# A change to a kernel

A Trainium2 kernel in raw Bass. Each change is traced through the code before it is run; then its result is given, and at the end why.

## The inputs

From the reference program:

~~~python
D_MODEL = 1024
BATCH = 1
SEQ = 512
DEPTH = 2
N_EVEN = (DEPTH + 1) // 2
N_ODD = DEPTH // 2
S5_WIDTH = D_MODEL // 2
S5_GROUP = 16
S5_GROUPS = S5_WIDTH // S5_GROUP
S5_STATE = 64
S5_DT_MIN = 1e-3
S5_DT_MAX = 1e-1
CONV_WIDTH = D_MODEL // 2
CONV_K = 31
MIX_IN = S5_WIDTH + 2 * CONV_WIDTH
MIX_WIDTH = S5_WIDTH + CONV_WIDTH
HEAD_DIM = 64
N_Q_HEADS = D_MODEL // HEAD_DIM
N_KV_HEADS = 2
Q_PER_KV = N_Q_HEADS // N_KV_HEADS
QKV_WIDTH = (N_Q_HEADS + 2 * N_KV_HEADS) * HEAD_DIM
WINDOW = 128
ROPE_THETA = 500000.0
ROPE_DIM = HEAD_DIM // 4
PEER_HEADS = 8
PEER_N_KEYS = 128
PEER_N_EXPERTS = PEER_N_KEYS * PEER_N_KEYS
PEER_QUERY_DIM = 256
PEER_HALF = PEER_QUERY_DIM // 2
PEER_TOPK = 16
PEER_TOKEN_BLOCK = 128
NORM_EPS = 1e-6
kernel_name = "hybrid_s5_conv_swa_peer"
~~~

The reference program's inputs, by name, type and shape:

~~~text
x: float32 [1, 512, 1024]
norm_mix: float32 [2, 1024]
norm_ffn: float32 [2, 1024]
norm_final: float32 [1024]
mix_w_in: float32 [1, 1024, 1536]
s5_lambda_re: float32 [1, 32, 64]
s5_lambda_im: float32 [1, 32, 64]
s5_log_step: float32 [1, 32]
s5_b_re: float32 [1, 32, 64, 16]
s5_b_im: float32 [1, 32, 64, 16]
s5_c_re: float32 [1, 32, 16, 64]
s5_c_im: float32 [1, 32, 16, 64]
s5_d: float32 [1, 32, 16]
s5_w_glu: float32 [1, 512, 512]
conv_dw_w: float32 [1, 31, 512]
conv_dw_b: float32 [1, 512]
conv_ln_g: float32 [1, 512]
conv_ln_b: float32 [1, 512]
mix_w_out: float32 [1, 1024, 1024]
attn_w_qkv: float32 [1, 1024, 1280]
attn_b_qkv: float32 [1, 1280]
attn_sinks: float32 [1, 16]
attn_w_o: float32 [1, 1024, 1024]
peer_w_q: float32 [2, 1024, 2048]
peer_sub_keys: float32 [2, 8, 2, 128, 128]
peer_u: float32 [2, 16384, 1024]
peer_v: float32 [2, 16384, 1024]
~~~

## The kernel

This version passes the check below. Parts that the changes do not touch are left out, as marked.

~~~python
import concourse.bass as bass
from concourse import mybir
from concourse.alu_op_type import AluOpType
from contextlib import ExitStack
import math
import numpy as np
P = 128
F32 = mybir.dt.float32
I32 = mybir.dt.int32
U32 = mybir.dt.uint32
F32R = mybir.dt.float32r
ALU = AluOpType
ACT = mybir.ActivationFunctionType
AX_X = mybir.AxisListType.X
SEQ, DM = 512, 1024
NB = SEQ // P
KD = DM // P
EPS = 1e-6
S5_W, S5_G, S5_H, S5_P = 512, 32, 16, 64
NST = S5_G * S5_P // P
UT = S5_W // P
CONV_K = 31
NH, NKV, HD, ROT = 16, 2, 64, 8
QKV = (NH + 2 * NKV) * HD
NEG = -1.0e30
PH, PK, TOPK = 8, 128, 16
# ... lines 27 to 30 left out
        self.eng, self.sem, self.n = eng, sem, 0
# ... lines 32 to 35 left out
class Sems:
    def __init__(self, nc, ctx, tag):
        self.nc, self.ctx, self.tag, self.made = nc, ctx, tag, []
    def __call__(self, name):
        s = self.nc.alloc_semaphore(self.tag + name)
        self.made.append(s)
        return s
    def block(self):
        self.ctx.callback(self.clear)
        return self.ctx.enter_context(self.nc.Block())
    def clear(self):
        self.nc.clear_and_free_semaphores(self.made)
# ... lines 48 to 87 stand in the diff
        self.squares, self.mean_ready = sem(tag + "_squares"), sem(tag + "_mean_ready")
# ... lines 89 to 115 stand in the diff
        tmp_s = work[:, 4:8, :].rearrange("p a t -> p (a t)")
        rot = work[:, 0:4, :]
        st = work[:, 4:8, :].rearrange("p (b r) t -> p b r t", b=2)
        pr = work[:, 8:16, :].rearrange("p (b r) t -> p b r t", b=2)
        diag = [sb("m0_diag", [P, 8, P], F32R), diag_lo]
        bT = sb("m0_bT", [P, 2, UT, P])
        cT = sb("m0_cT", [P, 2, NST, 32])
        cc = sb("m0_cc", [P, 3, NST, 32])
        sp = sb("m0_sp", [P, 3, NST])
        pv = sb("m0_pv", [P, 40, NST])
        pw = sb("m0_pw", [P, 2, 9, NST])
        dcol = sb("m0_dcol", [P, 4, UT])
# ... lines 128 to 134 stand in the diff
        s_win = [sem(f"weight_tile{i}_loaded") for i in range(4)]
        s_wuse = sem("weight_tiles_used")
# ... lines 137 to 150 left out
        s_pd, s_pp = sem("products_by_dve"), sem("products_by_pool")
# ... lines 152 to 154 left out
        s_yd, s_yg = sem("y_with_skip_ready"), sem("y_gelu_ready")
# ... lines 156 to 159 left out
        s_mean, s_cen, s_sq = sem("mean_ready"), sem("centred_ready"), sem("centred_squared")
        s_var, s_vr, s_sd, s_rs, s_yn = sem("var_ready"), sem("var_eps_ready"), sem("std_ready"), sem("rstd_ready"), sem("ln_scaled")
        s_lnout = sem("conv_branch_ready")
# ... lines 163 to 176 stand in the diff
            dve.scalar_tensor_tensor(yg[:, c, :], uT[:, c, :], dcol[:, 0, c:c + 1], bank[4 + c % 2][:, :],
# ... lines 178 to 200 stand in the diff
            pool.iota(iota[:, :], pattern=[[1, TOPK]], base=0, channel_multiplier=0,
                      allow_small_or_imprecise_dtypes=True).then_inc(s_iota, 1)
# ... lines 203 to 236 left out
            pool.wait_ge(s_z, NZ)
# ... lines 238 to 240 left out
            for k in range(NST):
                make_diag(min(8 * (k + 1), UT * CONV_K))
                pool.wait_ge(s_state, 2 * (k + 1))
                if k >= 2:
                    pool.wait_ge(s_cmm, k - 1)
                pool.tensor_tensor(pr[:, k % 2, 1, :], st[:, k % 2, 0, :], es[:, k, :], ALU.mult).then_inc(s_pp, 1)
# ... lines 247 to 253 stand in the diff
            for n in range(UT):
                act.wait_ge(s_z, n + 1)
                act.copy(uT[:, n, :], bank[n % 4][:, :]).then_inc(s_zact, 1)
            for i in range(UT):
                act.wait_ge(s_z, 4 + 2 * i + 1)
                if i >= 2:
                    act.wait_ge(s_zdve, i - 1)
                act.activation(gsg[:, i % 2, :], bank[(4 + 2 * i) % 4][:, :], ACT.Sigmoid).then_inc(s_zact, 1)
            for i in range(UT):
                act.wait_ge(s_tap, CONV_K * (i + 1))
                act.activation(cv[:, i, :], bank[6][:, :], ACT.Identity, bias=dcol[:, 1, i:i + 1]).then_inc(s_cv, 1)
                act.wait_ge(s_yd, i + 1)
                act.activation(yg[:, i, :], yg[:, i, :], ACT.Gelu).then_inc(s_yg, 1)
            for i in range(UT):
                act.wait_ge(s_cen, i + 1)
                act.activation(rot[:, i, :], cv[:, i, :], ACT.Square).then_inc(s_sq, 1)
            for i in range(UT):
                act.wait_ge(s_glu, i + 1)
                if i >= 2:
                    act.wait_ge(s_sout, i - 1)
                act.activation(gsg[:, i % 2, :], bank[i % 4][:, :], ACT.Sigmoid).then_inc(s_gs, 1)
            act.wait_ge(s_vr, 1)
            act.activation(st[:, 0, 0, :], st[:, 0, 1, :], ACT.Sqrt).then_inc(s_sd, 1)
            for i in range(UT):
# ... lines 278 to 283 stand in the diff
            def V(i):
                return pv[:, i, :]
# ... lines 286 to 310 left out
            ts(V(10), V(9), 1.0 / (2 * math.pi), MAGIC, ALU.mult, ALU.add)
# ... lines 312 to 314 left out
            c3 = 2 * math.pi - c1 - c2
            stt(V(12), V(11), -c1, V(9), ALU.mult, ALU.add)
# ... lines 317 to 323 stand in the diff
            ts(pw[:, 1, 0, :], V(20), 1.0, None, ALU.mult)
            for j in range(8):
# ... lines 326 to 329 left out
            dve.memset(ec[:, :, 0:1], 1.0).then_inc(s_first, 1)
            dve.memset(es[:, :, 0:1], 0.0).then_inc(s_first, 1)
            dve.sem_inc(s_pow, 1)
# ... lines 333 to 421 left out
            for i in range(UT):
                dve.tensor_tensor(cv[:, i, :], cv[:, i, :], bank[6][:, :], ALU.subtract).then_inc(s_cen, 1)
            for i in range(UT):
                dve.wait_ge(s_gs, i + 1)
                dve.tensor_tensor(hT[:, i, :], yg[:, i, :], gsg[:, i % 2, :], ALU.mult).then_inc(s_sout, 1)
            dve.wait_ge(s_var, 1)
            dve.tensor_scalar(st[:, 0, 1, :], bank[7][:, :], EPS, None, ALU.add).then_inc(s_vr, 1)
            dve.wait_ge(s_sd, 1)
            dve.reciprocal(st[:, 1, 0, :], st[:, 0, 0, :]).then_inc(s_rs, 1)
            dve.wait_ge(s_rs, 1)
            for i in range(UT):
                dve.tensor_tensor(cv[:, i, :], cv[:, i, :], st[:, 1, 0, :], ALU.mult).then_inc(s_yn, 1)
            for n in range(2 * NB):
                dve.wait_ge(s_o, n + 1)
# ... lines 436 to 445 stand in the diff
                if n >= 4:
                    m = n - 4
                    if m < 4:
                        pe.wait_ge(s_zact, m + 1)
                    elif m % 2 == 0:
# ... lines 451 to 454 left out
                for k in range(KD):
                    mm = pe.matmul(bank[n % 4][:, :], w[:, k, :], hT[:, k, :], start=(k == 0), stop=(k == KD - 1))
                mm.then_inc(s_z, 1)
# ... lines 458 to 485 left out
            for k in range(NST):
                if k + 1 < NST:
                    inputs(k + 1)
                while taps < min(8 * (k + 1), UT * CONV_K):
# ... lines 490 to 495 left out
                    for w, v in ((0, 0), (1, 0), (0, 1)):
                        mm = pe.matmul(bank[6][:, :], diag[w][:, taps % 8, :], vpad[v][:, i, j:j + SEQ],
# ... lines 498 to 505 left out
            for i in range(UT):
                mm = pe.matmul(bank[6][:, :], ones[:, :], cv[:, i, :], start=(i == 0), stop=(i == UT - 1))
            mm.then_inc(s_mean, 1)
            pe.wait_ge(s_yg, UT)
            for q in range(2):
                pe.wait_ge(s_win[(NZ + q) % 4], 16 * ((NZ + q) // 4 + 1))
            for i in range(UT):
                for k in range(UT):
                    w = wring[:, (NZ + k // 2) % 4, :].rearrange("p (k c) -> p k c", k=2)[:, k % 2, i * P:(i + 1) * P]
                    mm = pe.matmul(bank[i][:, :], w, yg[:, k, :], start=(k == 0), stop=(k == UT - 1))
                mm.then_inc(s_glu, 1)
            for i in range(UT):
# ... lines 518 to 540 stand in the diff
        def sb(name, shape, dt=F32):
            return ctx.enter_context(nc.sbuf_tensor(tag + name, shape, dt))
# ... lines 543 to 552 stand in the diff
        urow, vrow = sb("urow", [P, R, DM]), sb("vrow", [P, R, DM])
        diag = two("diag", [P, TOPK, P])
        sc2 = sb("sc2", [P, 2, PK])
        tops, topi = sb("tops", [P, 2, TOPK]), sb("topi", [P, 2, TOPK], U32)
        topf = sb("topf", [P, 2, TOPK])
        cand, cand2 = sb("cand", [P, TOPK, TOPK]), sb("cand2", [P, TOPK, TOPK])
        best, bestc = two("best", [P, TOPK]), sb("bestc", [P, TOPK], U32)
# ... lines 560 to 565 left out
        bankA = ctx.enter_context(nc.psum_tensor(tag + "psA", [P, SEQ], F32))
        bankB = ctx.enter_context(nc.psum_tensor(tag + "psB", [P, SEQ], F32))
        hp = ctx.enter_context(nc.psum_tensor(tag + "hp", [P, DM], F32))
        acc = [ctx.enter_context(nc.psum_tensor(f"{tag}acc{p}", [P, DM], F32)) for p in range(2)]
        tp = [bankA[:, :].rearrange("p (a b) -> p a b", a=4), bankB[:, :].rearrange("p (a b) -> p a b", a=4)]
        s_wqfree = sem("wq_buffers_used")
        s_wq = [sem(f"wq{c}_loaded") for c in range(2)]
        s_keys = [sem(f"keys{c}_loaded") for c in range(2)]
        s_q, s_qT = sem("query_tile_done"), sem("query_tile_taken")
        s_sd, s_S = sem("score_tile_done"), sem("score_tile_taken")
# ... lines 576 to 581 left out
        s_gelu, s_w = sem("gelu_ready"), sem("weights_ready")
        s_dgfree, s_dg = sem("diagonal_buffers_free"), sem("diagonals_ready")
# ... lines 584 to 592 stand in the diff
        keys_d = D["keysT"][layer].rearrange("n p c -> (n p) c")
        def held(eng, name, s, value):
            eng.wait_ge(s, value)
            eng.sem_inc(s_tick[name], 1)
        block = sem.block()
        @block.sync
        def _(sp):
# ... lines 600 to 612 stand in the diff
                held(pool, "pool", free, value)
                pool.indirect_dma_start(slots[:, k % R, :], None, table,
                                        bass.IndirectOffsetOnAxis(ap=ids[p][:, k:k + 1], axis=0))\
                    .then_inc(landed[k % R], 16)
            def step(v, b, more):
                p = b % 2
                if more:
                    held(pool, "pool", s_idu, v + 2)
                held(pool, "pool", s_idv, v + 1)
                for k in range(TOPK):
                    if more:
                        rows(1 - p, k, urow, s_ufree, s_ug, idu, utab, 16 * v + 16 + k + 1)
                    rows(p, k, vrow, s_vfree, s_vg, idv, vtab, 16 * v + k + 1)
            pool.wait_ge(s_idu, 1)
            for k in range(TOPK):
                rows(0, k, urow, s_ufree, s_ug, idu, utab, k + 1)
            with pool.Fori(0, PH - 1) as hd:
                for b in range(NB):
                    step(4 * hd + b, b, True)
            for b in range(NB):
                step(4 * (PH - 1) + b, b, b < NB - 1)
        @block.scalar
        def _(act):
# ... lines 636 to 638 left out
            def exponents(v, p):
                held(act, "act", s_best, v + 1)
                act.activation(e[p][:, :], best[p][:, :], ACT.Exp, bias=negm[p][:, 0:1],
                               accum_out=esum[p][:, 0:1]).then_inc(s_exp, 1)
            def take_queries(t, c):
                held(act, "act", s_q, t + 1)
                act.copy(qT[c][:, :], bankA[:, :]).then_inc(s_qT, 1)
            def weights(v, p):
# ... lines 647 to 650 left out
                for k in range(TOPK):
                    act.activation(diag[p][:, k, :], ident[:, :], ACT.Copy, scale=w[p][:, k:k + 1]).then_inc(s_dg, 1)
            def step(hd, b, last):
                v, p = 4 * hd + b, b % 2
                if not (last and b == NB - 1):
                    stage_h(v + 1, (b + 1) % NB)
                if not (last and b >= NB - 2):
                    exponents(v + 2, p)
                if b < 2 and not last:
# ... lines 660 to 668 stand in the diff
            weights(0, 0)
            with act.Fori(0, PH - 1) as hd:
                for b in range(NB):
# ... lines 672 to 677 stand in the diff
            def both(f):
                for c in range(2):
# ... lines 680 to 682 left out
            def take_scores(head):
                held(dve, "dve", s_sd, 2 * head + 2)
                for c, bank in enumerate((bankB, bankA)):
                    dve.tensor_copy(S[:, :, c, :], bank[:, :].rearrange("p (b k) -> p b k", b=NB)).then_inc(s_S, 1)
                held(dve, "dve", s_S, 2 * head + 2)
# ... lines 688 to 721 left out
            def dots(v, p):
# ... lines 723 to 732 left out
                dve.sem_inc(s_w, 1)
            def step(hd, b, last):
# ... lines 735 to 739 left out
                if b == 2 and not last:
                    take_scores(hd + 1)
                if not (last and b >= NB - 2):
                    route(p, (b + 2) % NB)
                if not (last and b == NB - 1):
                    dots(v + 1, 1 - p)
# ... lines 746 to 756 stand in the diff
            with dve.Fori(0, PH - 1) as hd:
                for b in range(NB):
                    step(hd, b, False)
            for b in range(NB):
# ... lines 761 to 771 stand in the diff
                mm.then_inc(s_q, 1)
            def scores(head, c):
                pe.wait_ge(s_keys[c], 16 * (head + 1))
                pe.wait_ge(s_qT, 2 * head + c + 1)
                for b in range(NB):
                    mm = pe.matmul((bankB, bankA)[c][:, b * PK:(b + 1) * PK], qT[c][:, b * P:(b + 1) * P],
                                   keys[c][:, :], start=True, stop=True, skip_group_check=True)
                mm.then_inc(s_sd, 1)
            def release(head, c):
                pe.wait_ge(s_sd, 2 * head + c + 1)
                pe.sem_inc(s_wqfree, 1)
            def step(hd, b, last):
                v, p = 4 * hd + b, b % 2
                if b == 0 and not last:
                    queries(hd + 1, 0)
                if b == 1 and not last:
                    scores(hd + 1, 0)
                    queries(hd + 1, 1)
                pe.wait_ge(s_accfree, v + 1)
# ... lines 791 to 796 stand in the diff
                        mm = pe.matmul(acc[p][:, half * 512:(half + 1) * 512], diag[p][:, k, :],
                                       vrow[:, k % R, half * 512:(half + 1) * 512],
                                       start=(k == 0), stop=(k == TOPK - 1))
                    mm.then_inc(s_vfree, 1)
                pe.wait_ge(s_vfree, 16 * v + 16 + R)
                pe.sem_inc(s_acc, 1)
                pe.sem_inc(s_dgfree, 1)
# ... lines 804 to 817 stand in the diff
                for b in range(NB):
# ... lines 819 to 835 stand in the diff
        cs = sb("cos_sin", [P, 2, NB, ROT])
# ... lines 837 to 842 left out
        qT = sb("qT", [P, NB, KD, P])
        kT = sb("kT", [P, NKV, P + SEQ])
        sc, pe_ = sb("scores", [P, 2, 4, 2 * P]), sb("probs", [P, 2, 4, 2 * P])
        pT = sb("probsT", [P, 2, 8, P])
        sm = sb("softmax_cols", [P, 2, 8, 4])
# ... lines 848 to 855 stand in the diff
        s_rope = sem("block_rotated")
        s_tq, s_tqt = sem("qk_turned"), sem("qk_turned_taken")
        s_s, s_sm, s_nm = sem("scores_done"), sem("scores_masked"), sem("maximum_ready")
        s_e, s_pn = sem("exponents_ready"), sem("probs_ready")
# ... lines 860 to 886 stand in the diff
                    act.copy(qT[:, b, 4 * q:4 * q + 4, :].rearrange("p a t -> p (a t)"), B(4 + q)).then_inc(s_tqt, 1)
                act.wait_ge(s_tq, 3 * b + 3)
                act.copy(kT[:, :, P + b * P:P + (b + 1) * P],
                         B(6)[:, 0:2 * P].rearrange("p (g t) -> p g t", g=2)).then_inc(s_tqt, 1)
            def exps(n):
                act.wait_ge(s_nm, n + 1)
                if n >= 2:
                    act.wait_ge(s_tpd, n - 1)
                for j in range(4):
                    act.activation(pe_[:, n % 2, j, :], sc[:, n % 2, j, :], ACT.Exp, bias=sm[:, n % 2, 2, j:j + 1],
                                   accum_out=sm[:, n % 2, 5, j:j + 1]).then_inc(s_e, 1)
                act.activation(sm[:, n % 2, 4, :], sm[:, n % 2, 3, :], ACT.Exp).then_inc(s_e, 1)
            exps(0)
            for n in range(QUADS):
                if n + 1 < QUADS:
                    exps(n + 1)
                act.wait_ge(s_tpd, n + 1)
                if n >= 2:
                    act.wait_ge(s_pv, n - 1)
                act.copy(pT[:, n % 2, :, :].rearrange("p (a c) t -> p a (c t)", a=2), bank[2][:, :, :]).then_inc(s_tpt, 1)
                act.wait_ge(s_pv, n + 1)
# ... lines 908 to 916 stand in the diff
                for q, (c0, cn) in enumerate(PIECES):
                    m = 3 * b + q
                    dve.wait_ge(s_p, m + 1)
                    ps = B(m % 4)
                    if q < 2:
                        dve.tensor_tensor(qk[:, b, 8 * q:8 * q + 8, :].rearrange("p n d -> p (n d)"), ps,
                                          bias[:, c0:c0 + cn], ALU.add).then_inc(s_pt, 1)
                    else:
                        dve.tensor_tensor(qk[:, b, NH:, :].rearrange("p n d -> p (n d)"), ps[:, 0:P],
                                          bias[:, c0:c0 + P], ALU.add).then_inc(s_chain, 1)
                        ch.n += 1
                        dve.tensor_tensor(v[:, b + 1, :], ps[:, P:2 * P], bias[:, c0 + P:c0 + 2 * P],
                                          ALU.add).then_inc(s_pt, 1)
# ... lines 930 to 970 left out
            for n in range(2 * NB):
                dve.wait_ge(s_o, n + 1)
# ... lines 973 to 990 stand in the diff
            def turn(b):
# ... lines 992 to 994 left out
                for q in range(2):
                    for t in range(4):
                        m = 4 * q + t
                        mm = pe.transpose(B(4 + q)[:, t * P:(t + 1) * P],
                                          qk[:, b, 2 * m:2 * m + 2, :].rearrange("p n d -> p (n d)"), ident[:, :])
                    mm.then_inc(s_tq, 1)
                for t in range(NKV):
                    mm = pe.transpose(B(6)[:, t * P:(t + 1) * P], kd[:, b, t, :, :].rearrange("p n d -> p (n d)"),
# ... lines 1003 to 1009 left out
            def scores(n):
                b, quad = n // 4, n % 4
                if n == 0:
                    pe.wait_ge(s_pt, 3 * NB)
                if n % 4 == 0:
                    pe.wait_ge(s_tqt, 3 * NB if n == 0 else 3 * NB)
                if n >= 2:
                    pe.wait_ge(s_sm, n - 1)
                for j in range(4):
                    hq = 4 * quad + j
                    r, grp = 64 * (hq % 2), hq // (NH // NKV)
                    mm = pe.matmul(bank[n % 2][:, j % 2, (j // 2) * 2 * P:(j // 2 + 1) * 2 * P],
                                   qT[r:r + 64, b, hq // 2, :], kT[r:r + 64, grp, b * P:(b + 2) * P],
                                   start=True, stop=True, skip_group_check=True, tile_position=(r, 0))
                mm.then_inc(s_s, 1)
# ... lines 1025 to 1027 left out
            for n in range(QUADS):
# ... lines 1029 to 1041 left out
                for j in range(4):
                    hq = 4 * quad + j
                    r, grp = 64 * (hq % 2), hq // (NH // NKV)
                    for side in range(2):
                        mm = pe.matmul(B(6 + n % 2)[r:r + 64, (j // 2) * P:(j // 2 + 1) * P],
                                       v[:, b + side, grp * HD:(grp + 1) * HD], pT[:, n % 2, 2 * SLOT[j] + side, :],
                                       start=(side == 0), stop=(side == 1), tile_position=(0, r))
                mm.then_inc(s_pv, 1)
            pe.wait_ge(s_pvt, QUADS)
            pe.wait_ge(s_wo, 16)
            for o in range(2 * NB):
                b, half = o // 2, o % 2
                for k in range(KD):
# ... lines 1055 to 1094 stand in the diff
    a = {k: np.asarray(v) for k, v in inputs.items()}
    f = np.float32
# ... lines 1097 to 1112 left out
    cols = np.stack([tiles(a[n][0].reshape(-1), UT) for n in ("s5_d", "conv_dw_b", "conv_ln_g", "conv_ln_b")], 1)
# ... lines 1114 to 1122 left out
    D = {"w_qkv": a["attn_w_qkv"][0], "b_qkv": a["attn_b_qkv"], "sinks": a["attn_sinks"].reshape(NH // 4, 2, 2).transpose(0, 2, 1).reshape(1, NH), "w_o": a["attn_w_o"][0],
         "rope": rope, "masks": masks, "g_fin": a["norm_final"][None],
         "keysT": keysT, "w_q": w_q, "g_ffn": a["norm_ffn"], "peer_u": a["peer_u"], "peer_v": a["peer_v"],
         "x": a["x"][0], "ident": np.eye(P, dtype=f), "g_mix": a["norm_mix"],
         "s5_scal": scal, "s5_bT": bT, "s5_cT": cT, "chan_cols": cols, "conv_w": conv_w,
         "w_in": a["mix_w_in"][0], "w_glu": a["s5_w_glu"][0], "w_out": a["mix_w_out"][0]}
# ... lines 1129 to 1138 left out
~~~

## The check

Each version is built for the chip and then run in the instruction-level simulator with its race detector on. The run must end, and the outputs must be finite and agree with the reference within bounds. A version can fail by a data race, a semaphore race, a deadlock, NaN or inf, wrong values, a read of memory that it has not written, or a refusal by the build. The simulator fills memory that was never written with NaN and refuses most reads of bytes that still belong to an earlier tile.

## Change 1, to the kernel above

~~~diff
--- before.py
+++ after.py
@@ -48,40 +48,6 @@
         self.nc.all_engine_barrier()
 def bc(ap, shape):
     return ap.broadcast_to(shape)
-def norm_act(act, N):
-    act.wait_ge(N.x_loaded, N.x_loaded_at)
-    for b in range(NB):
-        act.activation(N.h[:, b, :], N.x[:, b, :], ACT.Square,
-                       accum_out=N.stat[:, b:b + 1]).then_inc(N.squares, 1)
-    act.wait_ge(N.mean_ready, 1)
-    act.activation(N.stat[:, 8:8 + NB], N.stat[:, 4:4 + NB], ACT.Sqrt).then_inc(N.root, 1)
-    for n in range(2 * NB if N.hT is not None else 0):
-        b, half = n // 2, n % 2
-        act.wait_ge(N.turned, n + 1)
-        act.copy(N.hT[:, 4 * half:4 * half + 4, b * P:(b + 1) * P], N.tp[n % 2]).then_inc(N.hT_ready, 1)
-def norm_dve(dve, N):
-    dve.wait_ge(N.squares, NB)
-    dve.tensor_scalar(N.stat[:, 4:4 + NB], N.stat[:, 0:NB], 1.0 / DM, EPS, ALU.mult, ALU.add)\
-       .then_inc(N.mean_ready, 1)
-    dve.wait_ge(N.root, 1)
-    dve.reciprocal(N.stat[:, 12:12 + NB], N.stat[:, 8:8 + NB]).then_inc(N.rstd_ready, 1)
-    dve.wait_ge(N.rstd_ready, 1)
-    dve.wait_ge(N.g_loaded, 16)
-    for b in range(NB):
-        dve.scalar_tensor_tensor(N.h[:, b, :], N.x[:, b, :], N.stat[:, 12 + b:13 + b], N.g[:, :],
-                                 ALU.mult, ALU.mult).then_inc(N.h_ready, 1)
-def norm_pe(pe, N):
-    pe.wait_ge(N.ident_loaded, N.ident_loaded_at)
-    for n in range(2 * NB):
-        b, half = n // 2, n % 2
-        if half == 0:
-            pe.wait_ge(N.h_ready, b + 1)
-        if n >= 2:
-            pe.wait_ge(N.hT_ready, n - 1)
-        for q in range(4):
-            k = 4 * half + q
-            mm = pe.transpose(N.tp[n % 2][:, q, :], N.h[:, b, k * P:(k + 1) * P], N.ident)
-        mm.then_inc(N.turned, 1)
 class Norm:
     def __init__(self, sem, tag, x, h, hT, stat, g, tp, ident):
         self.x, self.h, self.hT, self.stat, self.g, self.tp, self.ident = x, h, hT, stat, g, tp, ident
@@ -89,27 +55,59 @@
         self.root, self.rstd_ready = sem(tag + "_root"), sem(tag + "_rstd_ready")
         self.g_loaded, self.h_ready = sem(tag + "_g_loaded"), sem(tag + "_h_ready")
         self.turned, self.hT_ready = sem(tag + "_turned"), sem(tag + "_hT_ready")
-        self.x_loaded_at = 0
-        self.ident_loaded_at = 0
-def hybrid_mixer(nc, D, x, ident, loaded, iota):
+    def act_sums(self, act, b, x_ready, value):
+        act.wait_ge(x_ready, value)
+        act.activation(self.h[:, b, :], self.x[:, b, :], ACT.Square,
+                       accum_out=self.stat[:, 0, b:b + 1]).then_inc(self.squares, 1)
+        act.wait_ge(self.mean_ready, b + 1)
+        act.activation(self.stat[:, 2, b:b + 1], self.stat[:, 1, b:b + 1], ACT.Sqrt).then_inc(self.root, 1)
+    def dve_scale(self, dve, b):
+        dve.wait_ge(self.squares, b + 1)
+        dve.tensor_scalar(self.stat[:, 1, b:b + 1], self.stat[:, 0, b:b + 1], 1.0 / DM, EPS, ALU.mult, ALU.add)\
+           .then_inc(self.mean_ready, 1)
+        dve.wait_ge(self.root, b + 1)
+        dve.reciprocal(self.stat[:, 3, b:b + 1], self.stat[:, 2, b:b + 1]).then_inc(self.rstd_ready, 1)
+        dve.wait_ge(self.rstd_ready, b + 1)
+        if b == 0:
+            dve.wait_ge(self.g_loaded, 16)
+        dve.scalar_tensor_tensor(self.h[:, b, :], self.x[:, b, :], self.stat[:, 3, b:b + 1], self.g,
+                                 ALU.mult, ALU.mult).then_inc(self.h_ready, 1)
+    def pe_turn(self, pe, b):
+        pe.wait_ge(self.h_ready, b + 1)
+        for n in (2 * b, 2 * b + 1):
+            if n >= 2:
+                pe.wait_ge(self.hT_ready, n - 1)
+            for q in range(4):
+                k = 4 * (n % 2) + q
+                mm = pe.transpose(self.tp[n % 2][:, q, :], self.h[:, b, k * P:(k + 1) * P], self.ident)
+            mm.then_inc(self.turned, 1)
+    def act_take(self, act, b):
+        for n in (2 * b, 2 * b + 1):
+            act.wait_ge(self.turned, n + 1)
+            half = n % 2
+            act.copy(self.hT[:, 4 * half:4 * half + 4, b * P:(b + 1) * P], self.tp[half]).then_inc(self.hT_ready, 1)
+    def act_all(self, act, x_ready, values):
+        for b in range(NB):
+            self.act_sums(act, b, x_ready, values[b])
+            if b:
+                self.act_take(act, b - 1)
+        self.act_take(act, NB - 1)
+def hybrid_mixer(nc, D, x, h, hT, low, stat, ident, loaded, iota):
     with ExitStack() as ctx:
         def sb(name, shape, dt=F32):
             return ctx.enter_context(nc.sbuf_tensor(name, shape, dt))
         sem = Sems(nc, ctx, "m0_")
-        late = sb("m0_late", [P, 8, SEQ])
-        h = late[:, :, :].rearrange("p (b two) t -> p b (two t)", two=2)
+        late = h[:, :, :].rearrange("p b (two t) -> p (b two) t", two=2)
         yg, cv = late[:, 0:4, :], late[:, 4:8, :]
         PAD = CONV_K - 1
-        with nc.sbuf_tensor("m0_vpad_lo", [P, UT, PAD + SEQ], F32R) as vpad_lo, \
-                nc.sbuf_tensor("m0_diag_lo", [P, 8, P], F32R) as diag_lo:
-            pass
-        hT = sb("m0_hT", [P, KD, SEQ])
+        vpad_lo, diag_lo = low
         wring = sb("m0_wring", [P, 4, 1024])
         uT = sb("m0_uT", [P, UT, SEQ])
         vpad = [sb("m0_vpad", [P, UT, PAD + SEQ], F32R), vpad_lo]
         gsg = sb("m0_gsg", [P, 2, SEQ])
         g = gsg[:, :, :].rearrange("p a t -> p (a t)")
         ec = sb("m0_ec", [P, NST, SEQ])
+        w_out = ec[:, :, :].rearrange("p (k two) t -> p k (two t)", two=2)
         es = sb("m0_es", [P, NST, SEQ])
         work = sb("m0_work", [P, 16, SEQ])
         tmp_c = work[:, 0:4, :].rearrange("p a t -> p (a t)")
@@ -128,7 +126,6 @@
         cw = sb("m0_cw", [P, UT, CONV_K])
         cw_hi, cw_lo = sb("m0_cw_hi", [P, UT, CONV_K], F32R), sb("m0_cw_lo", [P, UT, CONV_K])
         ones = sb("m0_ones", [P, P])
-        stat = sb("m0_stat", [P, 16])
         bank = [ctx.enter_context(nc.psum_tensor(f"m0_ps{i}", [P, SEQ], F32)) for i in range(8)]
         tp = [bank[6][:, :].rearrange("p (a b) -> p a b", a=4), bank[7][:, :].rearrange("p (a b) -> p a b", a=4)]
         s_par = sem("params_loaded")
@@ -163,14 +160,15 @@
         s_glu, s_gs, s_sout = sem("glu_done"), sem("glu_sigmoid_ready"), sem("s5_branch_ready")
         s_o, s_xr = sem("out_block_done"), sem("residual_added")
         s_iota = sem("iota_ready")
+        s_x = [sem(f"x{b}_loaded") for b in range(NB)]
+        s_wout = sem("w_out_loaded")
         N = Norm(sem, "n", x, h, hT, stat, g, tp, ident[:, :])
-        N.x_loaded, N.x_loaded_at = loaded, 32
-        N.ident_loaded, N.ident_loaded_at = loaded, 32
+        tp2 = [bank[i][:, :].rearrange("p (a b) -> p a b", a=4) for i in range(2)]
+        N2 = Norm(sem, "n2", x, h, hT, stat, g, tp2, ident[:, :])
         NZ = 12
         zcol = [0, 1, 2, 3] + [c for i in range(UT) for c in (8 + i, 4 + i)]
         win = D["w_in"].rearrange("(k p) (n c) -> n p k c", p=P, c=P)
         wglu = D["w_glu"].rearrange("(k p) c -> p k c", p=P)
-        wout = D["w_out"].rearrange("(k p) c -> k p c", p=P)
         block = sem.block()
         def skip(dve, c):
             dve.wait_ge(s_cmm, 4 * (c + 1))
@@ -178,23 +176,26 @@
                                      ALU.mult, ALU.add).then_inc(s_yd, 1)
         @block.sync
         def _(sp_):
-            sp_.dma_start(x[:, :, :], D["x"].rearrange("(b p) d -> p b d", p=P)).then_inc(loaded, 16)
+            for b in range(NB):
+                sp_.dma_start(x[:, b, :], D["x"][b * P:(b + 1) * P, :]).then_inc(s_x[b], 16)
             sp_.dma_start(ident[:, :], D["ident"]).then_inc(loaded, 16)
             sp_.dma_start(g, D["g_mix"][0:1, :].to_broadcast([P, DM])).then_inc(N.g_loaded, 16)
             for dst, src in ((sp[:, :, :], D["s5_scal"]), (bT[:, :, :, :], D["s5_bT"]), (cT[:, :, :, :], D["s5_cT"]),
                              (dcol[:, :, :], D["chan_cols"]), (cw[:, :, :], D["conv_w"])):
                 sp_.dma_start(dst, src).then_inc(s_par, 16)
-            for n in range(NZ + 2 + KD):
+            for n in range(NZ + 2):
                 if n >= 4:
                     sp_.wait_ge(s_wuse, n - 3)
                 slot = wring[:, n % 4, :]
                 if n < NZ:
                     dst, src = slot.rearrange("p (k c) -> p k c", k=KD), win[zcol[n]]
-                elif n < NZ + 2:
+                else:
                     dst, src = slot.rearrange("p (k c) -> p k c", k=2), wglu[:, 2 * (n - NZ):2 * (n - NZ) + 2, :]
-                else:
-                    dst, src = slot, wout[n - NZ - 2]
                 sp_.dma_start(dst, src).then_inc(s_win[n % 4], 16)
+            sp_.wait_ge(s_pd, 2 * NST)
+            sp_.dma_start(w_out, D["w_out"].rearrange("(k p) c -> p k c", p=P)).then_inc(s_wout, 16)
+            sp_.wait_ge(s_sout, UT)
+            sp_.dma_start(g, D["g_ffn"][0:1, :].to_broadcast([P, DM])).then_inc(N2.g_loaded, 16)
         @block.gpsimd
         def _(pool):
             pool.memset(ones[:, :], 1.0 / S5_W).then_inc(s_ones, 1)
@@ -247,7 +248,11 @@
                 pool.tensor_tensor(pr[:, k % 2, 3, :], st[:, k % 2, 1, :], es[:, k, :], ALU.mult).then_inc(s_pp, 1)
         @block.scalar
         def _(act):
-            norm_act(act, N)
+            for b in range(NB):
+                N.act_sums(act, b, s_x[b], 16)
+                if b:
+                    N.act_take(act, b - 1)
+            N.act_take(act, NB - 1)
             act.wait_ge(s_sin_in, 1)
             act.activation(pv[:, 20, :], pv[:, 15, :], ACT.Sin).then_inc(s_sin, 1)
             act.activation(pv[:, 21, :], pv[:, 15, :], ACT.Sin, scale=0.5).then_inc(s_sin, 1)
@@ -278,6 +283,7 @@
                 act.wait_ge(s_yn, i + 1)
                 act.activation(hT[:, 4 + i, :], cv[:, i, :], ACT.Silu, bias=dcol[:, 3, i:i + 1],
                                scale=dcol[:, 2, i:i + 1]).then_inc(s_lnout, 1)
+            N2.act_all(act, s_xr, [2, 4, 6, 8])
         @block.vector
         def _(dve):
             ch = Chain(dve, s_chain)
@@ -317,7 +323,8 @@
             stt(V(13), V(11), -c2, V(12), ALU.mult, ALU.add)
             stt(V(14), V(11), -c3, V(13), ALU.mult, ALU.add)
             dve.tensor_scalar(V(15), V(14), 3.1415925, -3.1415925, ALU.min, ALU.max).then_inc(s_sin_in, 1)
-            norm_dve(dve, N)
+            for b in range(NB):
+                N.dve_scale(dve, b)
             dve.wait_ge(s_sin, 2)
             stt(V(22), V(21), -2.0, V(21), ALU.mult, ALU.mult)
             ts(pw[:, 0, 0, :], V(22), 1.0, None, ALU.add)
@@ -436,10 +443,13 @@
                 b, half = n // 2, n % 2
                 xs = x[:, b, half * 512:(half + 1) * 512]
                 dve.tensor_tensor(xs, xs, bank[n][:, :], ALU.add).then_inc(s_xr, 1)
-            dve.wait_ge(s_xr, 2 * NB)
+                if half == 1:
+                    N2.dve_scale(dve, b)
         @block.tensor
         def _(pe):
-            norm_pe(pe, N)
+            pe.wait_ge(loaded, 16)
+            for b in range(NB):
+                N.pe_turn(pe, b)
             pe.wait_ge(N.hT_ready, 2 * NB)
             for n in range(NZ):
                 pe.wait_ge(s_win[n % 4], 16 * (n // 4 + 1))
@@ -518,23 +528,33 @@
                 pe.wait_ge(s_sq, i + 1)
                 mm = pe.matmul(bank[7][:, :], ones[:, :], rot[:, i, :], start=(i == 0), stop=(i == UT - 1))
             mm.then_inc(s_var, 1)
-            pe.wait_ge(s_glu, UT)
-            pe.sem_inc(s_wuse, 2)
+            def project(o, ks):
+                b, half = o // 2, o % 2
+                for k in ks:
+                    mm = pe.matmul(bank[o][:, :], hT[:, k, b * P:(b + 1) * P], w_out[:, k, half * 512:(half + 1) * 512],
+                                   start=(k == 0), stop=(k == KD - 1))
+                if k == KD - 1:
+                    mm.then_inc(s_o, 1)
+            pe.wait_ge(s_wout, 16)
             pe.wait_ge(s_sout, UT)
-            pe.wait_ge(s_yn, UT)
+            for o in range(2 * NB):
+                if o == 4:
+                    pe.wait_ge(s_yd, UT)
+                if o == 6:
+                    pe.wait_ge(s_cen, UT)
+                if o == 7:
+                    pe.wait_ge(s_vr, 1)
+                project(o, range(UT))
             pe.wait_ge(s_lnout, UT)
-            for k in range(KD):
-                n = NZ + 2 + k
-                pe.wait_ge(s_win[n % 4], 16 * (n // 4 + 1))
-                for o in range(2 * NB):
-                    b, half = o // 2, o % 2
-                    mm = pe.matmul(bank[o][:, :], hT[:, k, b * P:(b + 1) * P],
-                                   wring[:, n % 4, half * 512:(half + 1) * 512], start=(k == 0), stop=(k == KD - 1))
-                    if k == KD - 1:
-                        mm.then_inc(s_o, 1)
-                if k < KD - 1:
-                    mm.then_inc(s_wuse, 1)
-def peer(nc, D, layer, x, ident, loaded, iota):
+            for b in range(NB):
+                project(2 * b, range(UT, KD))
+                project(2 * b + 1, range(UT, KD))
+                if b == 1:
+                    pe.wait_ge(s_xr, 2)
+                if b:
+                    N2.pe_turn(pe, b - 1)
+            N2.pe_turn(pe, NB - 1)
+def peer(nc, D, layer, x, h, hT, stat, ident, iota, g_next, out=None):
     tag = f"p{layer}_"
     R = 8
     with ExitStack() as ctx:
@@ -543,10 +563,7 @@
         def two(name, shape, dt=F32):
             return [sb(f"{name}{p}", shape, dt) for p in range(2)]
         sem = Sems(nc, ctx, tag)
-        h = sb("h", [P, NB, DM])
-        hT = sb("hT", [P, KD, SEQ])
         g = sb("g", [P, DM])
-        stat = sb("stat", [P, 16])
         wq, keys = two("wq", [P, KD, P]), two("keys", [P, PK])
         qT = two("qT", [P, SEQ])
         S = sb("S", [P, NB, 2, PK])
@@ -584,9 +601,11 @@
         s_accfree, s_acc = sem("sum_buffers_free"), sem("sums_ready")
         s_chain = sem("dve_chain")
         s_tick = {n: sem(f"{n}_waits_passed") for n in ("pool", "dve", "act")}
-        N = Norm(sem, "n", x, h, hT, stat, g, tp, ident[:, :])
-        N.x_loaded, N.x_loaded_at = loaded, 32
-        N.ident_loaded, N.ident_loaded_at = loaded, 32
+        s_q0, s_qT0 = sem("first_query_piece_done"), sem("first_query_piece_taken")
+        s_sd0, s_S0 = sem("first_score_piece_done"), sem("first_score_piece_taken")
+        s_xb, s_out = sem("x_block_done"), sem("out_stored")
+        N = Norm(sem, "n", x, h, hT, stat, g[:, :], tp, ident[:, :])
+        PIECES = (slice(0, P), slice(P, SEQ))
         utab = D["peer_u"].rearrange("l e d -> (l e) d")
         vtab = D["peer_v"].rearrange("l e d -> (l e) d")
         wq_d = D["w_q"][layer].rearrange("n p c -> (n p) c")
@@ -600,13 +619,18 @@
             def load(n, c, row):
                 sp.dma_start(wq[c][:, :, :].rearrange("p k c -> p (k c)"), wq_d[row, :]).then_inc(s_wq[c], 16)
                 sp.dma_start(keys[c][:, :], keys_d[row, :]).then_inc(s_keys[c], 16)
-            sp.dma_start(g[:, :], D["g_ffn"][layer:layer + 1, :].to_broadcast([P, DM])).then_inc(N.g_loaded, 16)
             for c in range(2):
                 load(c, c, slice(c * P, (c + 1) * P))
+            sp.dma_start(g[:, :], g_next.to_broadcast([P, DM])).then_inc(N.g_loaded, 16)
             with sp.Fori(0, PH - 1) as hd:
                 for c in range(2):
                     sp.wait_ge(s_wqfree, 2 * hd + c + 1)
                     load(None, c, bass.ds((2 * hd + 2 + c) * P, P))
+            if out is not None:
+                for b in range(NB):
+                    sp.wait_ge(N.h_ready, b + 1)
+                    sp.dma_start(out[b * P:(b + 1) * P, :], h[:, b, :]).then_inc(s_out, 16)
+                sp.wait_ge(s_out, 16 * NB)
         @block.gpsimd
         def _(pool):
             def rows(p, k, slots, free, landed, ids, table, value):
@@ -660,9 +684,10 @@
                     take_queries(2 * hd + 2 + b, b)
                 if not (last and b == NB - 1):
                     weights(v + 1, 1 - p)
-            norm_act(act, N)
-            for c in range(2):
-                take_queries(c, c)
+            for n, cols in enumerate(PIECES):
+                for c in range(2):
+                    act.wait_ge(s_q0, 2 * n + c + 1)
+                    act.copy(qT[c][:, cols], acc[0][:, c * SEQ:(c + 1) * SEQ][:, cols]).then_inc(s_qT0, 1)
             stage_h(0, 0)
             exponents(0, 0)
             exponents(1, 1)
@@ -672,6 +697,11 @@
                     step(hd, b, False)
             for b in range(NB):
                 step(PH - 1, b, True)
+                N.act_sums(act, b, s_xb, b + 1)
+                if b and out is None:
+                    N.act_take(act, b - 1)
+            if out is None:
+                N.act_take(act, NB - 1)
         @block.vector
         def _(dve):
             ch = Chain(dve, s_chain)
@@ -746,11 +776,21 @@
                 held(dve, "dve", s_acc, v + 1)
                 ch.link(dve.tensor_tensor(x[:, b, :], x[:, b, :], acc[p][:, :], ALU.add))
                 dve.sem_inc(s_accfree, 1)
+                if last:
+                    dve.sem_inc(s_xb, 1)
+                    N.dve_scale(dve, b)
             dve.sem_inc(s_ufree, R)
             dve.sem_inc(s_accfree, 2)
-            norm_dve(dve, N)
-            take_scores(0)
+            def take_first(n, blocks):
+                for c, bank in enumerate((bankB, bankA)):
+                    dve.wait_ge(s_sd0, 2 * n + c + 1)
+                    dve.tensor_copy(S[:, blocks, c, :],
+                                    bank[:, :].rearrange("p (b k) -> p b k", b=NB)[:, blocks, :]).then_inc(s_S0, 1)
+                dve.wait_ge(s_S0, 2 * n + 2)
+            take_first(0, slice(0, 1))
             route(0, 0)
+            take_first(1, slice(1, NB))
+            dve.sem_inc(s_S, 2)
             route(1, 1)
             v_indices(0)
             dots(0, 0)
@@ -761,11 +801,11 @@
                 step(PH - 1, b, True)
         @block.tensor
         def _(pe):
-            def queries(head, c, first=False):
+            def queries(head, c):
                 pe.wait_ge(s_wq[c], 16 * (head + 1))
                 if c == 1:
                     pe.wait_ge(s_qT, 2 * head + 1)
-                elif not first:
+                else:
                     pe.wait_ge(s_S, 2 * head)
                 for k in range(KD):
                     mm = pe.matmul(bankA[:, :], wq[c][:, k, :], hT[:, k, :], start=(k == 0), stop=(k == KD - 1))
@@ -791,6 +831,8 @@
                 for k in range(TOPK):
                     if k == TOPK // 2 and b == 1 and not last:
                         scores(hd + 1, 1)
+                    if k == TOPK // 2 and last and b and out is None:
+                        N.pe_turn(pe, b - 1)
                     pe.wait_ge(s_dg, 16 * v + k + 1)
                     pe.wait_ge(s_vg[k % R], 32 * v + 16 * (k // R + 1))
                     for half in range(2):
@@ -804,14 +846,25 @@
                 if b == 1 and not last:
                     for c in range(2):
                         release(hd + 1, c)
-            norm_pe(pe, N)
-            pe.wait_ge(N.hT_ready, 2 * NB)
-            queries(0, 0, True)
-            scores(0, 0)
-            queries(0, 1)
-            scores(0, 1)
-            for c in range(2):
-                release(0, c)
+            for n, cols in enumerate(PIECES):
+                for c in range(2):
+                    pe.wait_ge(s_wq[c], 16)
+                    for k in range(KD):
+                        mm = pe.matmul(acc[0][:, c * SEQ:(c + 1) * SEQ][:, cols], wq[c][:, k, :], hT[:, k, cols],
+                                       start=(k == 0), stop=(k == KD - 1), skip_group_check=True)
+                    mm.then_inc(s_q0, 1)
+                for c in range(2):
+                    pe.wait_ge(s_keys[c], 16)
+                    pe.wait_ge(s_qT0, 2 * n + c + 1)
+                    for b in (range(1), range(1, NB))[n]:
+                        mm = pe.matmul((bankB, bankA)[c][:, b * PK:(b + 1) * PK], qT[c][:, b * P:(b + 1) * P],
+                                       keys[c][:, :], start=True, stop=True, skip_group_check=True)
+                    mm.then_inc(s_sd0, 1)
+            pe.wait_ge(s_sd0, 4)
+            pe.sem_inc(s_q, 2)
+            pe.sem_inc(s_qT, 2)
+            pe.sem_inc(s_sd, 2)
+            pe.sem_inc(s_wqfree, 2)
             pe.sem_inc(s_vfree, R)
             pe.sem_inc(s_dgfree, 2)
             with pe.Fori(0, PH - 1) as hd:
@@ -819,17 +872,16 @@
                     step(hd, b, False)
             for b in range(NB):
                 step(PH - 1, b, True)
-def attention_mixer(nc, D, x, ident, loaded):
+            if out is None:
+                N.pe_turn(pe, NB - 1)
+def attention_mixer(nc, D, x, h, hT, stat, ident):
     QUADS = NB * NH // 4
     SLOT = (0, 2, 1, 3)
     with ExitStack() as ctx:
         def sb(name, shape, dt=F32):
             return ctx.enter_context(nc.sbuf_tensor("at_" + name, shape, dt))
         sem = Sems(nc, ctx, "at_")
-        h = sb("h", [P, NB, DM])
-        hT = sb("hT", [P, KD, SEQ])
         g = sb("g", [P, DM])
-        stat = sb("stat", [P, 16])
         wqkv = sb("wqkv", [P, KD, QKV])
         wo = sb("wo", [P, KD, DM])
         bias = sb("bias", [P, QKV])
@@ -848,8 +900,9 @@
         bank = [ctx.enter_context(nc.psum_tensor(f"at_ps{i}", [P, 2, 512], F32)) for i in range(4)]
         def B(i):
             return bank[i // 2][:, i % 2, :]
-        tp = [B(6).rearrange("p (a b) -> p a b", a=4), B(7).rearrange("p (a b) -> p a b", a=4)]
-        s_w, s_wo, s_c = sem("wqkv_loaded"), sem("wo_loaded"), sem("constants_loaded")
+        tp = [B(0).rearrange("p (a b) -> p a b", a=4), B(1).rearrange("p (a b) -> p a b", a=4)]
+        s_w = [sem(f"wqkv_rows{i}_loaded") for i in range(KD // 2)]
+        s_wo, s_c = sem("wo_loaded"), sem("constants_loaded")
         s_pad = sem("padding_zeroed")
         s_p, s_pt = sem("qkv_piece_done"), sem("qkv_piece_taken")
         s_chain = sem("dve_chain")
@@ -860,27 +913,26 @@
         s_tpd, s_tpt = sem("probs_turned"), sem("probs_turned_taken")
         s_pv, s_pvt = sem("pv_done"), sem("pv_taken")
         s_o, s_xr = sem("out_block_done"), sem("residual_added")
-        N = Norm(sem, "n", x, h, hT, stat, g, tp, ident[:, :])
-        N.x_loaded, N.x_loaded_at = loaded, 32
-        N.ident_loaded, N.ident_loaded_at = loaded, 32
+        N = Norm(sem, "n", x, h, hT, stat, g[:, :], tp, ident[:, :])
         PIECES = [(0, 512), (512, 512), (1024, 256)]
         block = sem.block()
         @block.sync
         def _(sp):
-            sp.dma_start(g[:, :], D["g_mix"][1:2, :].to_broadcast([P, DM])).then_inc(N.g_loaded, 16)
-            sp.dma_start(wqkv[:, :, :], D["w_qkv"].rearrange("(k p) c -> p k c", p=P)).then_inc(s_w, 16)
+            w_d = D["w_qkv"].rearrange("(k p) c -> p k c", p=P)
+            for k in range(0, KD, 2):
+                sp.dma_start(wqkv[:, k:k + 2, :], w_d[:, k:k + 2, :]).then_inc(s_w[k // 2], 16)
             sp.dma_start(bias[:, :], D["b_qkv"].to_broadcast([P, QKV])).then_inc(s_c, 16)
             sp.dma_start(cs[:, :, :, :], D["rope"]).then_inc(s_c, 16)
             sp.dma_start(sinks[:, :], D["sinks"].to_broadcast([P, NH])).then_inc(s_c, 16)
             sp.dma_start(mask[:, :, :], D["masks"]).then_inc(s_c, 16)
             sp.dma_start(wo[:, :, :], D["w_o"].rearrange("(k p) c -> p k c", p=P)).then_inc(s_wo, 16)
+            sp.dma_start(g[:, :], D["g_ffn"][1:2, :].to_broadcast([P, DM])).then_inc(N.g_loaded, 16)
         @block.gpsimd
         def _(pool):
             pool.memset(kT[:, :, 0:P], 0.0).then_inc(s_pad, 1)
             pool.memset(v[:, 0, :], 0.0).then_inc(s_pad, 1)
         @block.scalar
         def _(act):
-            norm_act(act, N)
             for b in range(NB):
                 for q in range(2):
                     act.wait_ge(s_tq, 3 * b + q + 1)
@@ -908,9 +960,9 @@
                 b, quad = n // 4, n % 4
                 act.copy(hT[:, 2 * quad:2 * quad + 2, b * P:(b + 1) * P],
                          B(6 + n % 2)[:, 0:2 * P].rearrange("p (m t) -> p m t", m=2)).then_inc(s_pvt, 1)
+            N.act_all(act, s_xr, [2, 4, 6, 8])
         @block.vector
         def _(dve):
-            norm_dve(dve, N)
             ch = Chain(dve, s_chain)
             dve.wait_ge(s_c, 64)
             for b in range(NB):
@@ -973,18 +1025,18 @@
                 b, half = n // 2, n % 2
                 xs = x[:, b, half * 512:(half + 1) * 512]
                 dve.tensor_tensor(xs, xs, B(n), ALU.add).then_inc(s_xr, 1)
-            dve.wait_ge(s_xr, 2 * NB)
+                if half == 1:
+                    N.dve_scale(dve, b)
         @block.tensor
         def _(pe):
-            norm_pe(pe, N)
-            pe.wait_ge(N.hT_ready, 2 * NB)
-            pe.wait_ge(s_w, 16)
             def project(b):
                 for q, (c0, cn) in enumerate(PIECES):
                     m = 3 * b + q
                     if m >= 4:
                         pe.wait_ge(s_pt, m - 3)
                     for k in range(KD):
+                        if m == 0 and k % 2 == 0:
+                            pe.wait_ge(s_w[k // 2], 16)
                         mm = pe.matmul(B(m % 4)[:, 0:cn], hT[:, k, b * P:(b + 1) * P], wqkv[:, k, c0:c0 + cn],
                                        start=(k == 0), stop=(k == KD - 1))
                     mm.then_inc(s_p, 1)
@@ -1055,40 +1107,27 @@
                     mm = pe.matmul(B(o), hT[:, k, b * P:(b + 1) * P], wo[:, k, half * 512:(half + 1) * 512],
                                    start=(k == 0), stop=(k == KD - 1))
                 mm.then_inc(s_o, 1)
-def final_norm(nc, D, x, loaded, out):
-    with ExitStack() as ctx:
-        sem = Sems(nc, ctx, "f_")
-        h = ctx.enter_context(nc.sbuf_tensor("f_h", [P, NB, DM], F32))
-        g = ctx.enter_context(nc.sbuf_tensor("f_g", [P, DM], F32))
-        stat = ctx.enter_context(nc.sbuf_tensor("f_stat", [P, 16], F32))
-        N = Norm(sem, "n", x, h, None, stat, g, None, None)
-        N.x_loaded, N.x_loaded_at = loaded, 32
-        s_out = sem("out_stored")
-        block = sem.block()
-        @block.sync
-        def _(sp):
-            sp.dma_start(g[:, :], D["g_fin"].to_broadcast([P, DM])).then_inc(N.g_loaded, 16)
-            for b in range(NB):
-                sp.wait_ge(N.h_ready, b + 1)
-                sp.dma_start(out[b * P:(b + 1) * P, :], h[:, b, :]).then_inc(s_out, 16)
-            sp.wait_ge(s_out, 16 * NB)
-        @block.scalar
-        def _(act):
-            norm_act(act, N)
-        @block.vector
-        def _(dve):
-            norm_dve(dve, N)
+                if o == 3:
+                    pe.wait_ge(s_xr, 2)
+                if half == 1 and b:
+                    N.pe_turn(pe, b - 1)
+            N.pe_turn(pe, NB - 1)
 def build(nc, D, out):
     with ExitStack() as ctx:
         x = ctx.enter_context(nc.sbuf_tensor("x_res", [P, NB, DM], F32))
         ident = ctx.enter_context(nc.sbuf_tensor("ident", [P, P], F32))
-        loaded = ctx.enter_context(nc.semaphore("x_and_ident_loaded"))
+        loaded = ctx.enter_context(nc.semaphore("ident_loaded"))
         iota = ctx.enter_context(nc.sbuf_tensor("iota16", [P, TOPK], F32))
-        hybrid_mixer(nc, D, x, ident, loaded, iota)
-        peer(nc, D, 0, x, ident, loaded, iota)
-        attention_mixer(nc, D, x, ident, loaded)
-        peer(nc, D, 1, x, ident, loaded, iota)
-        final_norm(nc, D, x, loaded, out)
+        stat = ctx.enter_context(nc.sbuf_tensor("norm_stat", [P, 4, NB], F32))
+        h = ctx.enter_context(nc.sbuf_tensor("h", [P, NB, DM], F32))
+        with nc.sbuf_tensor("m0_vpad_lo", [P, UT, CONV_K - 1 + SEQ], F32R) as vpad_lo, \
+                nc.sbuf_tensor("m0_diag_lo", [P, 8, P], F32R) as diag_lo:
+            low = (vpad_lo, diag_lo)
+        hT = ctx.enter_context(nc.sbuf_tensor("hT", [P, KD, SEQ], F32))
+        hybrid_mixer(nc, D, x, h, hT, low, stat, ident, loaded, iota)
+        peer(nc, D, 0, x, h, hT, stat, ident, iota, D["g_mix"][1:2, :])
+        attention_mixer(nc, D, x, h, hT, stat, ident)
+        peer(nc, D, 1, x, h, hT, stat, ident, iota, D["g_fin"], out)
 def kernel(**inputs):
     import concourse.bacc as _bacc
     from concourse.bass_utils import run_bass_kernel_spmd as _run
~~~

### Trace

1. The diff in order.
 - Norm becomes per-block methods with `stat` as [P,4,NB].
 - The mixer borrows shared h, hT and `low`. x arrives in four DMAs on `s_x[b]`, and `w_out` overlays `ec`.
 - N2 (tp2 on banks 0 and 1, g reloaded into gsg) follows a reordered output projection.
 - peer starts from a ready hT. Its first queries go through `acc[0]` in PIECES, with new `s_q0`, `s_qT0`, `s_sd0`, `s_S0`. Its last head computes the next norm through bankA and bankB.
 - Attention drops its opening norm, splits wqkv over four semaphores and ends with a norm in B(0), B(1).
 - `final_norm` goes, and peer 1 stores `out`.

2. Space. h and hT are 16 KiB each and leave peer and attention as they enter `build`, so totals barely move. `low` is 4*542*4 + 4096 = 12768 bytes per partition, under the 16384 of hT opened next, so the overlay has the old layout.

3. First norm: can the engines wait in a cycle? ACT issues sums0, sums1, take0, sums2, take1, sums3, take2, take3. DVE scale b needs `squares` b+1 and `root` b+1, both from sums b. PE turn 1 at n=2 waits `hT_ready` 1, from take0, which needs only turn 0. No cycle. `pe.wait_ge(loaded, 16)` matches the single ident DMA. Each x block has its own semaphore, and DVE reads x only after `squares`.

4. Does the `w_out` DMA overwrite `ec` too early? It waits `s_pd` ≥ 32. Pool's printed products read `es`; the DVE lines that raise `s_pd` are left out, but the name and the two per k agree with 32. The weight ring now stops at n=13, needing `s_wuse` 10, which came before the removed increments. The g reload waits `s_sout` 4, after the last reader of gsg.

5. Output projection. Banks 0–3 were last read by the GLU sigmoids, covered by `s_sout`. Banks 4 and 5 wait `s_yd` 4, bank 6 `s_cen` 4, bank 7 `s_vr` 1. All eight groups stay open in separate banks, so no start clears another's bits. Blocks 0 and 1 finish, then `pe.wait_ge(s_xr, 2)` shows banks 0 and 1 read before turn 0 writes them. Take 0 overwrites hT columns 0–127, whose last reader precedes the turn on PE. ACT's Square overwrites yg and cv in h only after `s_xr`, which follows `s_o`, `s_lnout` and `s_sout`. Closed.

6. Does peer's PE read hT with no `hT_ready` wait? The mixer ends in `N2.act_take(act, NB - 1)`, and nothing inside the block waits on its last increments. The block exit and `self.nc.all_engine_barrier()` lie between. How the exit drains is not printed, so no failure follows here.

7. peer, first queries, n=0. PE writes `acc[0]` columns 0–127 of two banks and raises `s_q0` to 1 and 2. ACT copies them out, raising `s_qT0` to 1 and 2. PE waits each value before its own n=0 score, hence both before n=1 writes the same two banks. That PE-against-ACT bank pair is ordered.

8. First scores. At n=0, c=0, PE writes bankB columns 0–127 and raises `s_sd0` to 1; c=1 writes bankA and raises it to 2. DVE's `take_first(0, ...)` then waits 1 and reads bankB block 0, waits 2 and reads bankA block 0, raising `s_S0` to 2. At n=1, PE writes bankB columns 128–511. What holds that write until DVE has read block 0?

9. PE's waits before that write: `s_wq[c]` 16, `s_keys[0]` 16, and `s_qT0` 3. The last comes from an ACT copy gated by `pe` through `s_q0` 3. ACT waits nothing from DVE in this chain. `s_S0` is waited on only by DVE itself, and `s_S` gets its 2 only after `take_first(1, ...)`. So nothing orders DVE's read of bankB with PE's n=1 write into bankB, nor the bankA pair. The columns are disjoint (0–127 against 128–511), but the bank and all four quadrants are the same. The Trainium skill's page on PSUM says a TensorE write and a VectorE read in one bank and quadrant collide even at disjoint columns, and that guarding must go by bank and quadrant, not address.

10. Does timing hide it? Between them PE has sixteen 384-column query matmuls plus an ACT copy, while DVE has a 128-column copy per bank. Overlap in time is unlikely, but it is separation by duration, not by a semaphore. Before the change `queries` for a later head waited `s_S`, so both banks were read before any reuse; the first head now lacks that link.

11. Handover: PE adds 2 to `s_q`, `s_qT`, `s_sd` and `s_wqfree` after `s_sd0` 4. ACT's first own `s_qT` increment needs `s_q` 3, later on PE, so the increments are ordered. `queries(1, 0)` waits `s_S` 2, raised after both pieces are taken.

12. Last head, v=28 to 31. ACT's sums b waits `s_xb` b+1 after `weights(v + 1)`, so PE already has its next diagonals. PE at v=29, k=8, waits `h_ready` 1, which needs sums 0 only. At v=30 turn 1 needs `hT_ready` 1, from take 0, issued after sums 1. At v=31 turn 2 needs `hT_ready` 3 and 4, from take 1 after sums 2. No cycle. bankA and bankB were last read by `take_scores(7)`, earlier on DVE than `h_ready` 1. stage_h for a block precedes its Square on ACT.

13. Attention. PE at m=0 waits each row pair at k = 0, 2, 4, 6. At o=3 `s_xr` 2 covers B(0), B(1) before turn 0. g rows chain as g_ffn[0], g_mix[1], g_ffn[1], g_fin, which is the right order. The store waits `h_ready` per block and then `s_out` 64.

14. Weighing: values, deadlock and space come out clean. The one hole is the unordered same-bank pair in bankB and bankA at the start of each peer. Since the bytes are disjoint and far apart in time, a byte-level detector could let it through; one that goes by bank would report it. The forecast is a data race of the PSUM bank kind, held with moderate confidence.

Verdict before the run: it fails with a data race (chance of passing: 42 in 100).

### Result

The version failed with a data race.

~~~text
PsumBankConflict: PSUM bank conflict (core 0): PE WRITE(p0_psB) and the earlier DVE READ(p0_psB) both use PSUM bank 1, partitions 0-31, and nothing orders them: the earlier instruction is DVE instruction #384 and engine PE is only synchronized with DVE instructions through #383.
Prior Instruction I-4461 : DVE TensorCopy wait:S[p0_first_score_piece_done]>=1 out=[dt.float32@p0_S_set:[[1024, 128], [1, 128]]] in=[dt.float32@p0_psB_set:[[512, 128], [1, 128]]]  update:S[p0_first_score_piece_taken]++1
Current Instruction I-5401 :  PE Matmult wait:S[p0_first_query_piece_taken]>=3 out=[dt.float32@p0_psB_set+128:[[512, 128], [1, 128]]] in=[dt.float32@p0_keys0_set:[[128, 128], [1, 128]], dt.float32@p0_qT0_set+128:[[512, 128], [1, 128]]] start_tensor_calc=True stop_tensor_calc=True tile_size=(128, 128) tile_position=(0, 0) 
~~~

## Trying a fix

Steps 8 and 9 found this: DVE #384 is the `take_first(0, ...)` copy from `p0_psB`, and the PE write at `+128`, waiting only `s_qT0` 3, is the n=1 score. PE must wait for `s_S0` 2, which covers bankB and bankA.

~~~diff
--- before.py
+++ after.py
@@ -857,4 +857,6 @@
                     pe.wait_ge(s_keys[c], 16)
                     pe.wait_ge(s_qT0, 2 * n + c + 1)
+                    if n:
+                        pe.wait_ge(s_S0, 2)
                     for b in (range(1), range(1, NB))[n]:
                         mm = pe.matmul((bankB, bankA)[c][:, b * PK:(b + 1) * PK], qT[c][:, b * P:(b + 1) * P],
~~~

`s_S0` reaches 2 when both block-0 copies are done, so neither n=1 bank is written during a read. DVE needs only `s_sd0` 2 for that, so no cycle forms. The third increment follows `s_sd0` 3, after the c=0 wait, and follows the two counted increments. Both peers take the patch. The remaining risk is a fault in peer's last head or attention that this early stop hid; steps 12 and 13 found none. Chance of passing: 82 in 100.

The patched version passed the check.

The pass confirms that `s_S0` orders DVE's block-0 reads before the n=1 writes; the patched version was not run on a chip. It cures the fault. "PE must wait for `s_S0` 2" is too strong: by the code `c + 1` suffices (not run), because DVE raises `s_S0` first for bankB and then for bankA. At c=0 the patch also orders PE's bankB write behind DVE's bankA read, which the rule does not ask for. The `s_qT0` wait is the one that the message prints on that write; PE also passes `s_wq[c]` and `s_keys[0]` before it, and DVE raises neither.

## Why change 1 failed

The rule is the Trainium skill's, on its page on PSUM: order engines by bank and quadrant, not by address. On the removed path, `scores(0, c)` wrote all four blocks of a bank before DVE read it in `take_scores(0)`, and the next head's query waited on `s_S`.

If the two overlapped on a chip, the page says that an error is raised and that the read mostly returns wrong data. Sixteen query matmuls stand before the write on PE, so an overlap in a given run is likely rare (inferred, not run).

The trace in hindsight. The forecast was right. Steps 8 and 9 decided it and hold: they found the unordered pair and listed PE's waits. Step 10's separation by duration did not hide it from the checker. Step 4 rested partly on left-out lines that raise `s_pd` and `s_wuse`, step 12 on the left-out body of `stage_h`, and step 6 left the block exit open. The patched version differs only by the `s_S0` wait, so its pass settles in the simulator the other doubts, including the bankA pair, the `ec` overlay and the handover.

To carry over. When a PSUM fill is split into pieces that another engine reads in between, check that a semaphore orders that read, directly or through another engine, before the writer's next piece in the same bank and quadrant, even at disjoint columns.
